# A change to a kernel

A Trainium2 kernel in Tile. Each change is traced through the code before it is run; then its result is given, and at the end why.

## The inputs

From the reference program:

~~~python
D_MODEL = 1024
BATCH = 1
SEQ = 1024
DEPTH = 1
EPS = 1e-6
POOL_WINDOWS = (2, 4, 8, 16)
N_POOL_GROUPS = len(POOL_WINDOWS)
POOL_WIDTH = D_MODEL // 2
POOL_GC = POOL_WIDTH // N_POOL_GROUPS
HEAD_DIM = 64
N_Q_HEADS = (D_MODEL // 2) // HEAD_DIM
N_KV_HEADS = 2
GROUP = N_Q_HEADS // N_KV_HEADS
ATTN_WIDTH = N_Q_HEADS * HEAD_DIM
KV_WIDTH = N_KV_HEADS * HEAD_DIM
WINDOW = 128
BLOCK = 128
NEG_INF = -1e30
ROPE_THETA = 500000.0
ROT_DIM = HEAD_DIM // 4
N_BRANCHES = 2
GATE_WIDTH = N_BRANCHES * D_MODEL
IN_SPLITS = (POOL_WIDTH, POOL_WIDTH + ATTN_WIDTH, POOL_WIDTH + ATTN_WIDTH + KV_WIDTH,
             POOL_WIDTH + ATTN_WIDTH + 2 * KV_WIDTH)
IN_WIDTH = POOL_WIDTH + ATTN_WIDTH + 2 * KV_WIDTH + GATE_WIDTH
D_FF = 4 * D_MODEL
kernel_name = "hybrid_pool_swa_sink_gated_block"
_drawn_inputs = setup_inputs
def setup_inputs(seed: int = 0) -> dict:
    key = jax.random.key(seed)
    ks = jax.random.split(key, 16)
    nrm = jax.random.normal
    f32 = jnp.float32
    def gain(k):
        return 1.0 + 0.1 * nrm(k, (DEPTH, D_MODEL), f32)
    return {
        "x": nrm(ks[0], (BATCH, SEQ, D_MODEL), f32),
        "g_mix_pre": gain(ks[1]),
        "w_in": nrm(ks[2], (DEPTH, D_MODEL, IN_WIDTH), f32) * D_MODEL ** -0.5,
        "b_in": 0.02 * nrm(ks[3], (DEPTH, IN_WIDTH), f32),
        "w_pool": nrm(ks[4], (DEPTH, N_POOL_GROUPS, POOL_GC, POOL_GC), f32) * POOL_GC ** -0.5,
        "pool_scale": 1.0 + 0.1 * nrm(ks[5], (DEPTH, POOL_WIDTH), f32),
        "attn_sinks": 0.5 * nrm(ks[6], (DEPTH, N_Q_HEADS), f32),
        "w_branch_pool": nrm(ks[7], (DEPTH, POOL_WIDTH, D_MODEL), f32) * POOL_WIDTH ** -0.5,
        "w_branch_attn": nrm(ks[8], (DEPTH, ATTN_WIDTH, D_MODEL), f32) * ATTN_WIDTH ** -0.5,
        "w_out": nrm(ks[9], (DEPTH, D_MODEL, D_MODEL), f32) * D_MODEL ** -0.5,
        "g_mix_post": gain(ks[10]),
        "g_mlp_pre": gain(ks[11]),
        "w_up": nrm(ks[12], (DEPTH, D_MODEL, D_FF), f32) * D_MODEL ** -0.5,
        "w_down": nrm(ks[13], (DEPTH, D_FF, D_MODEL), f32) * D_FF ** -0.5,
        "g_mlp_post": gain(ks[14]),
    }
def setup_inputs(seed=0):
    import zlib
    import numpy as np
    out = dict(_drawn_inputs(seed))
    spreads = {}
    factors = {'b_in': 3.3, 'attn_sinks': 8.0}
    for name, (base, spread) in spreads.items():
        noise = np.random.default_rng([zlib.crc32(name.encode()), seed]).standard_normal(out[name].shape)
        drawn = base * np.exp(spread * noise) if base else spread * noise
        out[name] = __import__('jax').numpy.asarray(drawn.astype(out[name].dtype))
    for name, factor in factors.items():
        out[name] = (out[name] * factor).astype(out[name].dtype)
    return out
~~~

## The kernel

This version passes the check below. Parts that the changes do not touch are left out, as marked.

~~~python
import numpy as np
from contextlib import ExitStack
import concourse.bass as bass
import concourse.tile as tile
from concourse import mybir
from concourse._compat import with_exitstack
F32 = mybir.dt.float32
F32R = mybir.dt.float32r
AF = mybir.ActivationFunctionType
ALU = mybir.AluOpType
AX = mybir.AxisListType
P = 128
S = 1024
D = 1024
NT = S // P
NK = D // P
EPS = 1e-6
NEG = -1e30
WINDOWS = (2, 4, 8, 16)
NH = 8
HD = 64
ROT = 16
THETA = 500000.0
F = 4096
NF = F // P
HEAD_ORDER = (0, 4, 1, 5, 2, 6, 3, 7)
PASSES = ((0, 0), (0, 1), (1, 0))
C_ID = 0
C_MASK = C_ID + P
C_COS = C_MASK + 2 * P
C_SIN = C_COS + NT * 8
C_CNT = C_SIN + NT * 8
C_N = C_CNT + 16
V_G = 0
V_BU = V_G + 8
V_BG = V_BU + 4
V_PS = V_BG + 16
V_GM = V_PS + 4
V_N = V_GM + 8
@with_exitstack
def block_kernel(ctx: ExitStack, tc, xt, x, consts, vecs, sinks, b_qkv, g_post, g_mlp_post,
# ... lines 42 to 44 left out
    cp = ctx.enter_context(tc.tile_pool(name="cp", bufs=1))
    bcp = ctx.enter_context(tc.tile_pool(name="bcp", bufs=2))
    st = ctx.enter_context(tc.tile_pool(name="st", bufs=3))
    wp = ctx.enter_context(tc.tile_pool(name="wp", bufs=6))
    sp = ctx.enter_context(tc.tile_pool(name="sp", bufs=3))
    psa_pool = tc.tile_pool(name="psa", bufs=1, space=bass.MemoryType.PSUM)
    psum = {"pool": psa_pool.__enter__(), "bufs": {"sc": 1, "at": 3, "mm": 3}}
    z_dram, u_dram = (spill[i:j] for i, j in ((0, 16), (16, 20)))
    cnt = [0]
    def nm(s):
        cnt[0] += 1
        return f"{s}_{cnt[0]}"
    def stage(shape):
        return st.tile([P] + shape, F32, tag="st", name=nm("st"))
    def wslot(shape):
        return wp.tile([P] + shape, F32R, tag="wh", name=nm("wh"))
    yp_pool = tc.tile_pool(name="yy", bufs=4, side="right")
    yy = yp_pool.__enter__()
    ga_ = ctx.enter_context(tc.tile_pool(name="ga", bufs=6))
    ap_pool = tc.tile_pool(name="ap", bufs=1)
    ap_ = ap_pool.__enter__()
    def at(tag, bufs, shape, dt=F32):
        return ap_.tile([P] + shape, dt, tag=tag, name=nm(tag), bufs=bufs)
    def bank(tag, shape=None):
        return psum["pool"].tile([P] + (shape or [512]), F32, tag=tag, name=nm(tag), bufs=psum["bufs"][tag])
    def small(n=8, tag="sm"):
        return sp.tile([P, n], F32, tag=tag, name=nm(tag))
    def flat(t):
        return t.rearrange("p a b -> p (a b)")
    def f32(ap):
        return ap.bitcast(F32)
    def split(hi, lo, src, eng=dve, first=None):
        if first is None:
            act.copy(hi, src)
        else:
            first.tensor_copy(hi, src)
        eng.tensor_tensor(lo, src, f32(hi), ALU.subtract)
# ... lines 82 to 96 left out
    ROOT_D = D ** -0.5
# ... lines 98 to 116 left out
    cst = cp.tile([P, C_N], F32, name="cst")
    vec = cp.tile([P, V_N], F32, name="vec")
    ssq = cp.tile([P, NT], F32, name="ssq")
    ms1 = cp.tile([P, NT], F32, name="ms1")
    eps_y = cp.tile([P, NT], F32, name="eps_y")
    ngain = cp.tile([P, 16], F32, name="ngain")
    cp.tile([P, 24], F32, name="room")
    snk = cp.tile([P, NH], F32, name="snk")
    nsnk = cp.tile([P, NH], F32, name="nsnk")
    r1 = cp.tile([P, NT], F32, name="r1")
    eps = cp.tile([P, 1], F32, name="eps")
    dve.memset(eps, EPS)
    pad = sp.tile([P, 32], F32, name="pad", bufs=1)
# ... lines 130 to 138 left out
    def bcast(src, n):
        t = bcp.tile([P, 1024], F32, tag="bc", name=nm("bc"))
        nc.sync.dma_start(t[:, :n], src.unsqueeze(0).broadcast_to([P, n]))
        return t
    xpool = tc.tile_pool(name="xp", bufs=16, side="right", reuse_waits="tile")
# ... lines 144 to 146 left out
    zeros = xp.tile([P, 2, 512], F32R, tag="x", name="zeros")
    dve.memset(f32(zeros[:, 0, :]), 0.0)
    def mm_q(n, k, bq):
        for j, (xh, h) in enumerate(PASSES):
            pe.matmul(bq, xs_[k][n // 4][:, xh, n % 4 * P:(n % 4 + 1) * P], wq[k][:, h, :],
                      start=k == 0 and j == 0, stop=k == NK - 1 and j == 2)
    def bkv_of(n):
        return bkv[n // 2 * 2][:, n % 2, :] if n < 4 else bkv[n][:, 0, :]
    def mm_kv(n, k, joint=False):
        for j, (xh, h) in enumerate(PASSES):
            pe.matmul(bkv_of(n), xs_[k][n // 4][:, xh, n % 4 * P:(n % 4 + 1) * P],
                      wkv[k // 2][:, h, k % 2, :], start=k == 0 and j == 0 and not (joint and n % 2),
                      stop=k == NK - 1 and j == 2 and not (joint and n % 2 == 0))
    bq01 = bank("sc", [2, 512])
    bq = {0: bq01[:, 0, :], 1: bq01[:, 1, :], 2: bank("mm"), 3: bank("mm")}
    bkv = {0: bank("at", [2, 256]), 2: bank("at", [2, 256])}
    bz = bank("mm")
    for j in range(11):
        pe.matmul(bz, zeros[:, 0, :P], zeros[:, 0, :], start=j == 0, stop=j == 10)
    def token_square(n):
        t = at("s8", 3, [D])
        nc.sync.dma_start(t, x[n])
        act.activation(t, t, AF.Square, accum_out=ssq[:, n:n + 1])
    for k in range(NK):
        xs = at("s4", 4, [S])
        ws = stage([768]) if k else ws_first
        if k < 2:
# ... lines 174 to 183 left out
        halves_ = [xp.tile([P, 2, 512], F32R, tag="x", name=nm("x")) for _ in range(2)]
        gk = vec[:, V_G + k:V_G + k + 1]
        q = wslot([2, 512]) if k < 6 else ga_.tile([P, 2, 512], F32R, tag="ga", name=nm("wq"))
        if k % 2 == 0:
            wkv.append(ga_.tile([P, 2, 2, 256], F32R, tag="ga", name=nm("wkv")))
# ... lines 189 to 207 left out
    nc.sync.dma_start(snk, sinks.unsqueeze(0).broadcast_to([P, NH]))
    bq_b = bcast(b_qkv, 768)
    dve.tensor_scalar(nsnk, snk, -1.0, None, ALU.mult)
    khi = at("khi", 1, [S], F32R)
    klo = at("klo", 1, [S], F32R)
    vs, dvs = {}, {}
    qts = {}
    tfs = {}
    def pre_qkv(n):
        tf = yy.tile([P, 1024], F32, tag="y", name=nm("y")) if n in (2, 3) else at("qkv", 3, [1024])
# ... lines 218 to 226 left out
        b = sp.tile([P, 10, 2, 8], F32, tag="rb", name=nm("rb"), bufs=1)
# ... lines 228 to 233 left out
    def split_v(src, tag, bufs):
        t = at(tag, bufs, [2, 2, HD], F32R)
        split(t[:, :, 0, :], t[:, :, 1, :], src, pool, pool)
        return t.rearrange("p a l d -> p a (l d)")
    def post_qkv(n):
        tf = tfs.pop(n)
        t = tf[:, :768].rearrange("p (h d) -> p h d", d=HD)
        if n:
            bt, bk = bank("at"), bank("at")
        else:
            b = bank("sc", [2, 512])
# ... lines 245 to 247 left out
        pe.transpose(bk[:, :P], tf[:, 512:640], ident)
        qt = at("qt", 2, [2, 512], F32R)
        split(qt[:, 0, :], qt[:, 1, :], bt)
        ks = slice(n * P, (n + 1) * P)
        split(khi[:, ks], klo[:, ks], bk[:, :P])
        qts[n] = qt
        vf = at("vf", 3, [2, HD])
        pool.tensor_copy(vf, t[:, 10:12, :])
        vfs[n] = vf
        vs[n] = split_v(vf, "v", 4)
        if n:
            dv = at("df", 1, [2, HD])
            pool.tensor_tensor(dv, vf, vfs.pop(n - 1), ALU.subtract)
            dvs[n] = split_v(dv, "dv", 3)
    scores = {}
    SCALE = HD ** -0.5
    def wide(ap):
        return ap.unsqueeze(1).unsqueeze(1).broadcast_to([P, 2, 2, P])
    def score(n, g):
# ... lines 267 to 269 left out
        if g == 0:
            scores[n] = at("s8", 3, [2, 4, P])
        s4 = scores[n][:, :, 2 * g:2 * g + 2, :]
        sb = bank("sc", [2, 2, 256])
# ... lines 274 to 283 left out
    def score_prev(n, g):
        s4, other = prev.pop((n, g))
        dve.copy_predicated(s4, wide(from_prev), other)
    def softmax_max(n):
        s8 = scores[n].rearrange("p a b k -> p (a b) k")
        nmx, es, den = (sp.tile([P, NH], F32, tag=t, name=nm(t)) for t in ("nmx", "es", "den"))
        dve.tensor_reduce(nmx, s8, AX.X, ALU.max)
        dve.scalar_tensor_tensor(nmx, nmx, -SCALE, nsnk, ALU.mult, ALU.min)
        dve.tensor_tensor(es, snk, nmx, ALU.add)
        soft[n] = s8, nmx, es, den
    def softmax_exp(n, heads):
        s8, nmx, es, den = soft[n]
        if heads[0] == 0:
            act.activation(es, es, AF.Exp)
        for h in heads:
            act.activation(s8[:, h], s8[:, h], AF.Exp, scale=SCALE, bias=nmx[:, h:h + 1], accum_out=den[:, h:h + 1])
    def softmax_scale(n):
        s8, nmx, es, den = soft.pop(n)
        dve.tensor_tensor(den, den, es, ALU.add)
        dve.reciprocal(den, den)
        dve.tensor_tensor(s8, s8, den.unsqueeze(2).broadcast_to([P, NH, P]), ALU.mult)
    probs = {}
    def attend_t(n):
        s8 = scores.pop(n)
        pt = [at("s4", 4, [NH, P], F32R) for _ in range(2)]
        for kv in range(2):
            b = bank("at", [4, P])
            for m in range(4):
                pe.transpose(b[:, m], s8[:, kv, m], ident)
            split(*(t[:, 4 * kv:4 * kv + 4] for t in pt), b)
        probs[n] = pt, None
    def attend_own(n):
        if n:
            pt = probs[n][0]
            pc = [at("s4", 4, [NH, P], F32R) for _ in range(2)]
            for t, s in zip(pc, pt):
                dve.tensor_tensor(t, f32(s), own_t.unsqueeze(1).broadcast_to([P, NH, P]), ALU.mult)
            probs[n] = pt, pc
    def attend_v(n):
        pt, pc = probs.pop(n)
        yt = yy.tile([P, 2, 4, P], F32, tag="y", name=nm("yt"))
        terms = ((vs[n - 1], pt), (dvs[n], pc)) if n else ((vs[0], pt),)
        rows = y_dram[n // 4][:, :, n % 4 * P:(n % 4 + 1) * P]
        for kv in range(2):
            yb = bank("at", [4, P])
            mms = [(v, p) for v, pp in terms for p in pp]
            for j, (v, p) in enumerate(mms):
# ... lines 331 to 336 left out
    rb = bcp.tile([P, 1024], F32, tag="bc", name="rb_all")
    def make_rb(th):
        b = bank("mm")
        for i in range(4):
            n = 4 * th + i
            pe.transpose(b[:, i * P:(i + 1) * P], r1[:, n:n + 1].broadcast_to([P, P]), ident)
        act.copy(rb[:, th * 512:(th + 1) * 512], b)
    def load_w(src, shape):
        ws = stage(shape)
        nc.sync.dma_start(ws, src)
        hi, lo = wslot(shape), wslot(shape)
        split(hi, lo, ws)
        return hi, lo
    def mm_fm(bs, whi, wlo, rhs, nk):
        for k in range(nk):
            for th in range(2):
                for hl in range(2):
                    pe.matmul(bs[th], whi[:, k, :], rhs(k, hl, th), start=k == 0 and hl == 0, stop=False)
            for th in range(2):
                pe.matmul(bs[th], wlo[:, k, :], rhs(k, 0, th), start=False, stop=k == nk - 1)
    def xr(k, hl, th):
        return xs_[k][th][:, hl, :]
    OPERAND = {1: "B11", 2: "B21", 3: "B22", 4: "T4", 5: "T1", 6: "T2", 7: "T3"}
    class Pairs:
        def __init__(self, src, big, result, close_first, close0, close1):
            self.src, self.big, self.result = src, big, result
            self.close_first, self.close0, self.close1 = close_first, close0, close1
            self.X = {n: [None] * 4 for n in OPERAND.values()}
            self.raw, self.w, self.sums, self.f0, self.b1 = {}, {}, {}, {}, {}
        def load(self, f, t=None):
            t = stage([NK, P]) if t is None else t
            nc.sync.dma_start(t, self.src[f])
            self.raw[f] = t
        def load_sums(self, p):
            if 2 * p + 1 >= self.src.shape[0]:
                return
            q = self.sums[p] = ga_.tile([P, 2, 4, P], F32, tag="ga", name=nm("ws"))
            a21 = self.src[2 * p + 1][:, :4]
            pool.dma_start(q, a21.unsqueeze(1).broadcast_to([P, 2, 4, P]))
            pool.dma_start(q[:, 1], self.src[2 * p + 1][:, 4:], accum_op=ALU.add)
            pool.dma_start(q[:, 0], self.src[2 * p][:, :4], accum_op=ALU.add)
        def load_pair(self, p, t=None):
            self.load(2 * p)
            t = stage([NK, P]) if t is None else t
            nc.sync.dma_start(t[:, :4], self.src[2 * p + 1][:, 4:])
            self.raw[2 * p + 1] = t
# ... lines 383 to 396 left out
        def prepare(self, p):
            self.load(2 * p)
            self.operand(p, 1)
            self.operand(p, 2)
        def mm(self, b, p, i, kts=range(4), after=False):
            w, xo = self.w[p, i], self.X[OPERAND[i]]
            for kt in kts:
                for j, (wh, xh) in enumerate(PASSES):
                    pe.matmul(b, w[:, wh, kt, :], xo[kt][:, xh, :], start=not after and kt == 0 and j == 0,
                              stop=kt == 3 and j == 2, skip_group_check=after)
        def m1(self, p, b, f=None):
            self.b1[p] = b
            self.mm(b, p, 1)
            self.f0[p] = self.result() if f is None else f
            act.copy(self.f0[p][:, 512:], b)
        def m2(self, p):
            b = self.b1.pop(p)
            self.mm(b, p, 2, after=True)
            self.close_first(self.f0[p][:, :512], b)
        def rest(self, p, f1, b6, b7, b5, done=(), then=None, b4=None):
            f0 = self.f0.pop(p)
            u2 = f0[:, 512:]
            if 6 not in done:
                self.mm(b6, p, 6)
            dve.tensor_tensor(u2, b6, u2, ALU.subtract)
            if p in self.b1:
                self.f0[p] = f0
                self.m2(p)
            if 7 not in done:
                self.mm(b7, p, 7)
            v7 = f1[:, 512:] if b4 is None else f1[:, :512]
            dve.tensor_tensor(v7, u2, b7, ALU.add)
            if then:
                then()
            self.mm(b5, p, 5)
            dve.tensor_tensor(f1[:, 512:], v7, b5, ALU.subtract)
            if b4 is None:
                self.mm(b7, p, 4, after=True)
                dve.tensor_tensor(f1[:, :512], u2, b7, ALU.add)
            else:
                self.mm(b4, p, 4)
                dve.tensor_tensor(v7, v7, b4, ALU.add)
            self.close1(2 * p + 1, f1)
            self.mm(b5, p, 3, after=True)
            dve.tensor_tensor(u2, b5, u2, ALU.subtract)
            self.close0(2 * p, f0)
    wu, wb = {}, {}
    late, between = [], ([], [])
    def flush(todo):
        while todo:
            todo.pop(0)()
    def ar(shape):
        return ga_.tile([P] + shape, F32R, tag="ga", name=nm("ar"))
    def load_u(gi):
        ws = stage([NK, P])
        nc.sync.dma_start(ws, w_u[gi])
        def parts():
            wu[gi] = wslot([NK, P]), wslot([NK, P])
            split(*wu[gi], ws)
        between[1].append(parts)
    def load_wb(gi):
        ws = stage([D])
        nc.sync.dma_start(ws, w_bp[gi])
        def parts():
            hi, lo = wb[gi] = wslot([D]), wslot([D])
            sc = vec[:, V_PS + gi:V_PS + gi + 1]
            act.activation(hi, ws, AF.Identity, scale=sc)
            dve.scalar_tensor_tensor(lo, ws, sc, f32(hi), ALU.mult, ALU.subtract)
        between[0].append(parts)
    def u_half(gi, th):
        if th == 0:
            ut[gi] = ga_.tile([P, S], F32, tag="ga", name=nm("u"))
# ... lines 469 to 484 left out
    def wb_half(gi, dj):
        if dj == 0:
            wt[gi] = ga_.tile([P, D], F32, tag="ga", name=nm("wt"))
# ... lines 488 to 493 left out
        def out():
            act.copy(t[:, sl], b)
            if dj == 1:
                nc.sync.dma_start(wbp_dram[:, :, gi, :].rearrange("m c n -> c m n"),
                                  t.rearrange("c (m n) -> c m n", n=P))
        between[dj].append(out)
    ut, wt, wpts, held = {}, {}, [], [False]
    def others():
        for n in range(4, NT):
# ... lines 503 to 509 left out
            if n == NT - 2:
                load_u(3)
            bkv[n] = bank("at" if n == 4 else "mm", [1, 256])
            for k in range(NK):
                mm_kv(n, k)
# ... lines 515 to 522 left out
        wpt = bcp.tile([P, 2, 4, P], F32R, tag="bc", name="wpt")
# ... lines 524 to 534 left out
    def release():
        held[0] = False
        while len(held) > 1:
            flush(between[held.pop()])
    stream = others()
    owed = [0.0]
    def fill(t):
        owed[0] += t
        while owed[0] > 0:
            c = next(stream, None)
            if c is None:
                owed[0] = 0.0
                return
            owed[0] -= c
# ... lines 549 to 562 left out
    def y_place():
        return flat(yy.tile([P, 2, 512], F32, tag="y", name=nm("t")))
    def gate_first(f, b):
        dve.tensor_tensor(f, b, rb[:, :512], ALU.mult)
    def gate_close(m, f):
        act.activation(f, f, AF.Sigmoid, bias=vec[:, V_BG + m:V_BG + m + 1])
        nc.scalar.dma_start(z_dram[m], f)
    def gate_close0(m, f):
        dve.tensor_tensor(f[:, 512:], f[:, 512:], rb[:, 512:], ALU.mult)
        gate_close(m, f)
    def gate_close1(m, f):
        dve.tensor_tensor(f, f, rb, ALU.mult)
        gate_close(m, f)
    def gate_result():
        return flat(yy.tile([P, 2, 512], F32, tag="y", name=nm("z")))
    gt = Pairs(w_g, ar, gate_result, gate_first, gate_close0, gate_close1)
    raw_x = {}
    def load_x(kt, place):
        for k in (kt, 4 + kt):
            t = place()
            nc.sync.dma_start(t, xt[k])
            raw_x.setdefault(kt, []).append(t)
# ... lines 585 to 602 left out
    LOW, HIGH = range(4), range(4, 8)
    with tc.manual_schedule(engines={mybir.EngineType.PE, mybir.EngineType.DVE, mybir.EngineType.Activation}):
# ... lines 605 to 638 left out
        for n in range(NT):
# ... lines 640 to 663 left out
            if n == 6:
                load_x(0, lambda: at("qkv", 3, [S]))
            elif n == 7:
                gt.prepare(0)
# ... lines 668 to 676 left out
        load_x(1, lambda: ga_.tile([P, S], F32, tag="ga", name=nm("xr")))
        for _ in build_gate(0, lambda: xp.tile([P, 2, 512], F32R, tag="x", name=nm("T"))):
# ... lines 679 to 681 left out
    psum["pool"] = ctx.enter_context(tc.tile_pool(name="ps", bufs=4, space=bass.MemoryType.PSUM,
                                                reuse_waits="tile"))
    psum["bufs"] = {"at": 4, "mm": 4}
    gp_pool = tc.tile_pool(name="gp", bufs=17, reuse_waits="tile")
    gp = gp_pool.__enter__()
    def g32(shape):
        return gp.tile([P] + shape, F32, tag="g", name=nm("g"))
    def gr(shape):
        return gp.tile([P] + shape, F32R, tag="g", name=nm("gr"))
    NG0, NHELD = 8, 6
    def first(p):
        gt.m1(p, bank("mm"), g32([S]) if 2 <= p < NHELD else None)
    def second(p):
        gt.m2(p)
        if p >= NHELD:
            nc.scalar.dma_start(z_dram[2 * p], gt.f0.pop(p))
    def later_builds():
        for kt in (1, 2, 3):
            yield from build_gate(kt, lambda: gr([2, 512]))
    with tc.manual_schedule(engines={mybir.EngineType.PE, mybir.EngineType.DVE, mybir.EngineType.Activation,
# ... lines 702 to 708 left out
        for p in range(NG0):
# ... lines 710 to 722 left out
            if p == 1:
                load_x(3, lambda: ga_.tile([P, S], F32, tag="ga", name=nm("xr")))
# ... lines 725 to 734 left out
    def load_attn():
        for kh in range(2):
            for th in range(2):
                ws = stage([2, 512])
                nc.sync.dma_start(ws, y_dram[th][:, 2 * kh:2 * kh + 2])
                hi = xp.tile([P, 2, 512], F32R, tag="x", name=nm("yahi"))
                lo = xp.tile([P, 2, 512], F32R, tag="x", name=nm("yalo"))
                split(hi, lo, ws)
                asp[th][kh] = (hi, lo)
    for p in range(8):
# ... lines 745 to 750 left out
        for i in (6, 7, 5, 4, 3) if p else (5, 4, 3):
            gt.operand(p, i)
        tag = "at" if p % 2 == 0 else "mm"
        gt.rest(p, gate_result(), bank(tag), bank(tag), bank(tag), then=load_attn if p == 7 else None,
                b4=None if p else bank("mm"))
    def gate_load(m):
        t = g32([S])
        nc.sync.dma_start(t, z_dram[m])
        return t
    def branch(w, rhs, z):
        whi, wlo = load_w(w, [4, P])
        bs = [bank("mm"), bank("mm")]
        mm_fm(bs, whi, wlo, rhs, 4)
        for th in range(2):
            sl = slice(th * 512, (th + 1) * 512)
            dve.tensor_tensor(z[:, sl], z[:, sl], bs[th], ALU.mult)
        return z
    def pool_part(gi):
        u = yy.tile([P, S], F32, tag="y", name=nm("d"))
        nc.sync.dma_start(u, u_dram[gi])
        for _ in pool_in(gi, u, y_place):
            pass
        hi = xp.tile([P, S], F32R, tag="x", name=nm("yphi"))
        lo = xp.tile([P, S], F32R, tag="x", name=nm("yplo"))
        split(hi, lo, u)
        ysp[gi] = hi, lo
    ysp, za = {}, []
    for m in range(8):
        za.append(branch(w_ba[m], lambda k, hl, th: asp[th][k // 2][hl][:, k % 2, :], gate_load(8 + m)))
        if m in (2, 3, 5, 6):
            pool_part({2: 1, 3: 0, 5: 2, 6: 3}[m])
    mg = []
    def merge(m, zp):
        mt = []
        for th in range(2):
            sl = slice(th * 512, (th + 1) * 512)
            (pool if m < 6 else dve).tensor_tensor(zp[:, sl], zp[:, sl], za[m][:, sl], ALU.add)
            t = ar([2, 512]) if th == 1 and 1 <= m <= 6 else gr([2, 512])
            split(t[:, 0, :], t[:, 1, :], zp[:, sl])
            mt.append(t)
        mg.append(mt)
    wos = []
    def load_wo(k, tile_):
        s_ = stage([D])
        nc.sync.dma_start(s_, w_o[k])
        hi, lo = tile_("wohi"), tile_("wolo")
        split(hi, lo, s_)
        wos.append((hi, lo))
    def wo_early(name):
        return yy.tile([P, D], F32R, tag="y", name=nm(name))
    for m in range(8):
        if m in (4, 6):
            load_wo(m // 2 - 2, wo_early)
        zp = branch(wbp_dram[m], lambda k, hl, th: ysp[k][hl][:, th * 512:(th + 1) * 512], gate_load(m))
        if m < 7:
            merge(m, zp)
    xpool.__exit__(None, None, None)
    xqpool = tc.tile_pool(name="xq", bufs=4, side="right", reuse_waits="tile")
    xq = xqpool.__enter__()
    opool = tc.tile_pool(name="wo", bufs=12, side="right", reuse_waits="tile")
    wo = opool.__enter__()
    for k in range(2, NK):
        if k == 3:
            merge(7, zp)
            gpost_b = bcast(g_post, D)
        load_wo(k, lambda name: wo.tile([P, D], F32R, tag="wo", name=nm(name)))
    def mean_sq(src_halves, junk_halves):
        a = small(2, "sq")
        for i in range(2):
            act.activation(junk_halves[i], src_halves[i], AF.Square, scale=ROOT_D, accum_out=a[:, i:i + 1])
        b = small()[:, :1]
        dve.tensor_scalar(b, a[:, 0:1], EPS, None, ALU.add)
        r = small(1, "rr")
        rsqrt_sum(r, a[:, 1:2], b)
        return r
    def halves(t):
        return t[:, :512], t[:, 512:]
    hs = [None] * NT
    obs = {}
    def out_mm(n, ks):
        th, i = n // 4, n % 4
        if n not in obs:
            tag = "at" if n in (0,) else "mm"
            obs[n] = bank(tag), bank(tag)
        for k in ks:
            for hl in range(2):
                l = mg[k][th][:, hl, i * P:(i + 1) * P]
                for whl in range(2 - hl):
                    for dj in range(2):
                        pe.matmul(obs[n][dj], l, wos[k][whl][:, dj * 512:(dj + 1) * 512],
                                  start=k == 0 and hl == 0 and whl == 0, stop=k == NK - 1 and hl == 1)
    def out_post(n):
        bs = obs.pop(n)
        xs = stage([D])
        nc.sync.dma_start(xs, x[n])
        t = (bcp.tile([P, D], F32, tag="bc", name=nm("x1")) if n == 4 else
             xq.tile([P, D], F32, tag="x1", name=nm("x1")))
        r = mean_sq(bs, halves(t))
        for dj in range(2):
            sl = slice(dj * 512, (dj + 1) * 512)
            dve.scalar_tensor_tensor(t[:, sl], bs[dj], r, gpost_b[:, sl], ALU.mult, ALU.mult)
        dve.tensor_tensor(xs, xs, t, ALU.add)
        nc.sync.dma_start(x1_dram[n], xs)
        act.activation(t, xs, AF.Identity, scale=r1[:, n:n + 1])
        hs[n] = t
    def square_x1(n):
        t = stage([D])
        nc.sync.dma_start(t, x1_dram[n])
        act.activation(t, t, AF.Square, scale=ROOT_D, accum_out=ms1[:, n:n + 1])
    def close_eps():
        dve.tensor_scalar(ms1, ms1, EPS, None, ALU.add)
        dve.tensor_tensor(eps_y, r1, r1, ALU.mult)
        dve.tensor_tensor(eps_y, eps_y, ms1, ALU.mult)
        dve.tensor_tensor(eps_y, eps_y, eps_y, ALU.mult)
        dve.tensor_scalar(eps_y, eps_y, EPS, None, ALU.mult)
    def gain(k):
        return vec[:, V_GM + k:V_GM + k + 1]
    def split_gain(t, src, k):
        act.activation(t[:, 0, :], src, AF.Identity, scale=gain(k))
        dve.scalar_tensor_tensor(t[:, 1, :], src, gain(k), f32(t[:, 0, :]), ALU.mult, ALU.subtract)
    raw = [None] * 4
    def tr_block(th, k):
        b = bank("at", [4, P])
        for i in range(4):
            pe.transpose(b[:, i, :], hs[4 * th + i][:, k * P:(k + 1) * P], ident)
        return flat(b)
    def build_first(kt, h):
        if h == 0:
            raw[kt] = g32([2, 512])
        k = 4 * h + kt
        b = tr_block(0, k)
        t = gr([2, 512])
        split_gain(t, b, k)
        act.activation(raw[kt][:, h, :], b, AF.Identity, scale=gain(k))
        X["B21" if h else "B11"][kt] = t
    def build_second(kt):
        b12, b22 = tr_block(1, kt), tr_block(1, 4 + kt)
        if kt % 2:
            tmp = stage([2, 512])
        else:
            tmp = ga_.tile([P, 2, 512], F32, tag="ga", name=nm("tt"))
        r11, r21 = raw[kt][:, 0, :], raw[kt][:, 1, :]
        t3, t2 = tmp[:, 0, :], tmp[:, 1, :]
        act.activation(t3, b12, AF.Identity, scale=gain(kt))
        dve.scalar_tensor_tensor(r11, b12, ngain[:, 8 + kt:9 + kt], r11, ALU.mult, ALU.add)
        dve.scalar_tensor_tensor(t2, b22, gain(4 + kt), r11, ALU.mult, ALU.add)
        dve.scalar_tensor_tensor(t3, b22, ngain[:, 12 + kt:13 + kt], t3, ALU.mult, ALU.add)
        dve.tensor_tensor(r21, r21, t2, ALU.subtract)
        for name, src in (("T2", t2), ("T1", r11), ("T3", t3), ("B22", b22), ("T4", r21)):
            if name == "B22":
                t = ar([2, 512])
            else:
                t = (yy.tile([P, 2, 512], F32R, tag="y", name=nm(name)) if kt == 0 else
                     fp.tile([P, 2, 512], F32R, tag="T", name=nm(name)))
            if name == "B22":
                split_gain(t, src, 4 + kt)
            else:
                split(t[:, 0, :], t[:, 1, :], src)
            X[name][kt] = t
    def up_close_first(f, b):
        act.activation(f, b, AF.Relu)
    f_odd = {}
    def up_close0(m, f):
        act.activation(f[:, 512:], f[:, 512:], AF.Relu)
        act.activation(f, f, AF.Square)
        def store():
            g = f_odd.pop(m + 1)
            t = g32([2, 512])
            s4 = bcp.tile([P, 1024], F32, tag="bc", name=nm("s4"))[:, :512]
            dve.tensor_tensor(t[:, 0, :], f[:, 512:], g[:, 512:], ALU.add)
            dve.tensor_tensor(t[:, 1, :], t[:, 0, :], f[:, :512], ALU.subtract)
            dve.tensor_tensor(f[:, 512:], f[:, :512], f[:, 512:], ALU.subtract)
            dve.tensor_tensor(s4, g[:, :512], t[:, 1, :], ALU.subtract)
            fd = f_dram[m // 2]
            q = nc.sync if m < NF - 2 else nc.scalar
            q.dma_start(fd[:, 4:6, :], t)
            q.dma_start(fd[:, 0:2, :], f.rearrange("p (a b) -> p a b", b=512))
            q.dma_start(fd[:, 6, :], s4)
        stores.append(store)
    stores = []
    def flush():
        while stores:
            stores.pop()()
    def up_close1(m, f):
        act.activation(f, f, AF.Relu)
        act.activation(f, f, AF.Square)
        f_odd[m] = f
        nc.scalar.dma_start(f_dram[m // 2][:, 2:4, :], f.rearrange("p (a b) -> p a b", b=512))
    def up_big(shape):
        return xq.tile([P] + shape, F32R, tag="x1", name=nm("wx"))
    up = Pairs(w_up, up_big, lambda: g32([S]), up_close_first, up_close0, up_close1)
    X = up.X
    for ks in (range(NK - 1), range(NK - 1, NK)):
        out_mm(0, ks)
        out_mm(1, ks)
    out_post(0)
    out_post(1)
    for n in range(2, NT):
        if n == 5:
            for k in range(NK):
                out_mm(n, (k,))
                build_first(k // 2, k % 2)
        else:
            out_mm(n, range(NK))
        out_post(n)
        if n == 5:
            for p in range(3):
                up.prepare(p)
    opool.__exit__(None, None, None)
    fpool = tc.tile_pool(name="fp", bufs=12, side="right", reuse_waits="tile")
    fp = fpool.__enter__()
    gfin_b = bcast(g_mlp_post, D)
    NP = NF // 2
    NF0 = 6
    A_OF = {1: 0, 7: 1, 2: 2, 4: 3, 5: 4, 6: 5, 3: 6}
    B_OF = {"B11": (0, 0), "B12": (0, 1), "B21": (1, 0), "B22": (1, 1)}
    NS = NF // 4
    w_rows = w_dn.rearrange("(s k h) p n -> s h p k n", k=2, h=2)
    f_rows = f_dram.rearrange("(s k) p c n -> s c p k n", k=2)
    early_raw, opers = {}, {}
    def f_block(c, s_):
        return f_rows[s_, c]
    def w_block(name, s_):
        h, dj = B_OF[name]
        return w_rows[s_, h][:, :, dj * 512:(dj + 1) * 512]
    up.prepare(3)
    up.prepare(4)
    up.load_sums(0)
    up.load_pair(0)
    up.load_sums(1)
    def first_kt(kt):
        up.mm(b6, 0, 6, (kt,))
        up.mm(b7, 0, 7, (kt,))
    for p in range(3):
        up.m1(p, bank("mm"))
    build_second(0)
    up.m2(0)
    up.m1(3, bank("mm"))
    build_second(1)
    up.m2(1)
    up.m1(4, bank("mm"))
    up.prepare(5)
    up.operand(0, 6)
    b6, b7 = bank("at"), bank("at")
    build_second(2)
    up.m2(2)
    for i in (7, 5, 4, 3):
        up.operand(0, i)
    up.m2(4)
    up.m1(5, bank("mm"))
    first_kt(0)
    build_second(3)
    up.m2(3)
    first_kt(1)
    up.m2(5)
    first_kt(2)
    first_kt(3)
    up.load_pair(1, g32([NK, P]))
    up.load_sums(2)
    up.rest(0, ga_.tile([P, S], F32, tag="ga", name="f1_first"), b6, b7, bank("at"), done=(6, 7),
            b4=bank("mm"))
    for p in range(1, NP):
        first = p < NF0
        for i in (6, 7, 5, 4, 3) if first else (1, 6, 2, 7, 5, 4, 3):
            up.operand(p, i)
        tag = "at" if p % 2 == 0 else "mm"
        if p == NP - 1:
            for s_, (ft, wt) in ((0, (stage([2, 512]), stage([2, 512]))), (1, (stage([2, 512]), g32([2, 512]))),
                                 (2, (g32([2, 512]), g32([2, 512])))):
                nc.sync.dma_start(ft, f_block(A_OF[1], s_))
                nc.sync.dma_start(wt, w_block("B11", s_))
                early_raw[s_] = ft, wt
            fo = wslot([2, 512]), wslot([2, 512])
            split(*fo, early_raw[0][0])
            wo_ = gr([2, 512]), gr([2, 512])
            split(*wo_, early_raw[0][1])
            opers[1, 0] = fo, wo_
        if p < NP - 1:
            up.load_pair(p + 1, g32([NK, P]))
        up.load_sums(p + 2)
        if 4 <= p < 4 + NT:
            square_x1(p - 4)
        elif p == 4 + NT:
            close_eps()
        if not first:
            up.m1(p, bank(tag))
        flush()
        up.rest(p, g32([S]), bank(tag), bank(tag), bank(tag))
    flush()
    fpool.__exit__(None, None, None)
    gp_pool.__exit__(None, None, None)
    xqpool.__exit__(None, None, None)
    yp_pool.__exit__(None, None, None)
    rpool = tc.tile_pool(name="rp", bufs=24, side="right", reuse_waits="tile")
    rp = rpool.__enter__()
    dl = ctx.enter_context(tc.tile_pool(name="dl", bufs=16, reuse_waits="tile"))
    def acc4(name):
        return [dl.tile([P, 512], F32, tag="acc", name=nm(name), bufs=16) for _ in range(4)]
    def raw_tile():
        return dl.tile([P, 2, 512], F32, tag="raw", name=nm("raw"), bufs=4)
    sq = sp.tile([P, 2, NT], F32, tag="fsq", name="fsq", bufs=1)
    rr = sp.tile([P, NT], F32, tag="frr", name="frr", bufs=1)
    junk = dl.tile([P, 512], F32, tag="junk", name="junk", bufs=1)
    res, xf = {}, {}
    def resident(name, s_):
        t = rp.tile([P, 2, 512], F32, tag="w", name=nm(name))
        nc.sync.dma_start(t, w_block(name, s_))
        res[name, s_] = t
    def streamed(name, s_):
        t = raw_tile()
        nc.sync.dma_start(t, w_block(name, s_))
        return t
    def operands(i, s_):
        if i == 1 and s_ in early_raw:
            ft, wt = early_raw[s_]
        else:
            ft = raw_tile()
            nc.sync.dma_start(ft, f_block(A_OF[i], s_))
            if i == 1:
                resident("B11", s_)
                if s_ - 3 in early_raw:
                    resident("B11", s_ - 3)
                wt = res["B11", s_]
            elif i == 5:
                resident("B12", s_)
                wt = res["B11", s_]
                dve.tensor_tensor(wt, res["B12", s_], wt, ALU.subtract)
            elif i == 2:
                wt = streamed("B21", s_)
            elif i == 3:
                resident("B22", s_)
                wt = res["B22", s_]
            elif i == 6:
                wt = res["B11", s_]
                dve.tensor_tensor(wt, res["B22", s_], wt, ALU.subtract)
            elif i == 7:
                wt = res["B12", s_]
                dve.tensor_tensor(wt, res["B22", s_], wt, ALU.subtract)
            else:
                wt = streamed("B21", s_)
                dve.tensor_tensor(wt, wt, res["B11", s_], ALU.subtract)
        fo = wslot([2, 512]), wslot([2, 512])
        split(*fo, ft)
        wo_ = ar([2, 512]), ar([2, 512])
        split(*wo_, wt)
        opers[i, s_] = fo, wo_
    def down_mm(i, s_, bs, after, order):
        for s2, k2, t in order:
            fo, wo_ = opers[i, s2]
            for j, (fh, wh) in enumerate(PASSES):
                pe.matmul(bs[t], fo[fh][:, k2, t * P:(t + 1) * P], wo_[wh][:, k2, :],
                          start=not after and s2 == 0 and k2 == 0 and j == 0,
                          stop=s2 == NS - 1 and k2 == 1 and j == 2, skip_group_check=after)
    def fin_sq(n, dj, v):
        act.activation(junk, v, AF.Square, scale=ROOT_D, accum_out=sq[:, dj, n:n + 1])
    def fin_gain(dj, o, v):
        dve.tensor_tensor(o, v, gfin_b[:, dj * 512:(dj + 1) * 512], ALU.mult)
    def fin_half(n, dj, v):
        fin_sq(n, dj, v)
        fin_gain(dj, v, v)
    def load_x1(n):
        t = rp.tile([P, 2, 512], F32, tag="w", name=nm("xf"))
        nc.sync.dma_start(flat(t), x1_dram[n])
        xf[n] = t
    def add_eps(ns, dj):
        dve.tensor_tensor(sq[:, dj, ns], sq[:, dj, ns], eps_y[:, ns], ALU.add)
    def fin_out(n, hv):
        if n not in xf:
            t = stage([2, 512])
            nc.sync.dma_start(flat(t), x1_dram[n])
            xf[n] = t
        for dj in (1, 0):
            o = xf[n][:, dj, :]
            dve.scalar_tensor_tensor(o, hv[dj][n % 4], rr[:, n:n + 1], o, ALU.mult, ALU.add)
            (nc.scalar if dj and n == NT - 1 else nc.sync).dma_start(out[n][:, dj * 512:(dj + 1) * 512], o)
    PRODUCTS = (1, 5, 2, 3, 6, 7, 4)
    LATE = 3
    steps = [(i, s_) for i in PRODUCTS for s_ in range(NS)]
    u, v, c11, c12 = acc4("u"), acc4("v"), acc4("c11"), acc4("c12")
    banks = {}
    AHEAD = 2
    for j in range(1, AHEAD):
        operands(*steps[j])
    for j, (i, s_) in enumerate(steps):
        if j + AHEAD < len(steps):
            operands(*steps[j + AHEAD])
        if s_ == 0 and i not in (2, 3):
            tag = "mm" if i in (5, 7) else "at"
            banks[i] = [bank(tag) for _ in range(4)]
        bs = banks[{2: 1, 3: 5}.get(i, i)]
        if i != 4 or s_ < NS - LATE:
            down_mm(i, s_, bs, i in (2, 3), [(s_, k2, t) for k2 in range(2) for t in range(4)])
            if s_ < NS - 1:
                continue
        elif s_ < NS - 1:
            continue
        for t in range(4):
            if i == 1:
                act.copy(u[t], bs[t])
            elif i == 5:
                act.copy(v[t], bs[t])
            elif i == 2:
                act.copy(c11[t], bs[t])
                fin_half(t, 0, c11[t])
            elif i == 3:
                act.copy(c12[t], bs[t])
            elif i == 6:
                dve.tensor_tensor(u[t], u[t], bs[t], ALU.add)
                dve.tensor_tensor(c12[t], c12[t], u[t], ALU.add)
                dve.tensor_tensor(v[t], v[t], u[t], ALU.add)
                fin_half(t, 1, c12[t])
            elif i == 7:
                dve.tensor_tensor(v[t], v[t], bs[t], ALU.add)
                dve.tensor_tensor(u[t], u[t], bs[t], ALU.add)
                fin_half(4 + t, 1, v[t])
            else:
                n = 4 + t
                down_mm(i, s_, bs, False, [(s2, k2, t) for s2 in range(NS - LATE, NS) for k2 in range(2)])
                dve.tensor_tensor(u[t], u[t], bs[t], ALU.add)
                fin_sq(n, 0, u[t])
                fin_gain(0, c11[t], u[t])
                rsqrt_sum(rr[:, n:n + 1], sq[:, 0, n:n + 1], sq[:, 1, n:n + 1])
                fin_out(n, (c11, v))
        if i == 7:
            add_eps(slice(4, NT), 1)
            for n in range(4, NT):
                load_x1(n)
        if i == 6:
            add_eps(slice(0, 4), 1)
            rsqrt_sum(rr[:, 0:4], sq[:, 0, 0:4], sq[:, 1, 0:4], 4)
            for n in range(4):
                fin_out(n, (c11, c12))
    rpool.__exit__(None, None, None)
def _layout(inputs):
    a = {k: np.asarray(v) for k, v in inputs.items()}
    f = np.float32
    c = np.ascontiguousarray
    w_in, b_in = a["w_in"][0], a["b_in"][0]
    q = w_in[:, 512:1024].reshape(D, NH, HD)[:, HEAD_ORDER, :].reshape(D, 512)
    bq = b_in[512:1024].reshape(NH, HD)[list(HEAD_ORDER)].reshape(512)
    def fm(w, nm_):
        kk = w.shape[0] // P
        return c(w.reshape(kk, P, nm_, P).transpose(2, 1, 0, 3))
    x = a["x"][0]
    consts = np.zeros((P, C_N), f)
    consts[:, C_ID:C_ID + P] = np.eye(P, dtype=f)
    consts[:, C_MASK:C_MASK + P] = np.triu(np.ones((P, P), f), 1)
    consts[:, C_MASK + P:C_MASK + 2 * P] = np.triu(np.ones((P, P), f))
    inv = f(THETA) ** (-np.arange(0, ROT, 2, dtype=f) / f(ROT))
    ang = np.arange(S, dtype=f)[:, None] * inv[None, :].astype(f)
    for col, t in ((C_COS, np.cos(ang)), (C_SIN, np.sin(ang))):
        consts[:, col:col + NT * 8] = t.reshape(NT, P, 8).transpose(1, 0, 2).reshape(P, NT * 8)
    consts[:, C_CNT:C_CNT + 16] = (f(1.0) / np.arange(1, 17, dtype=f))[None, :]
    vecs = np.concatenate([
        a["g_mix_pre"][0].reshape(8, P).T,
        b_in[:512].reshape(4, P).T,
        b_in[1280:].reshape(16, P).T,
        a["pool_scale"][0].reshape(4, P).T,
        a["g_mlp_pre"][0].reshape(8, P).T,
    ], axis=1)
    return [
        ("xt", c(x.T).reshape(NK, P, S)),
        ("x", x.reshape(NT, P, D)),
        ("consts", consts),
        ("vecs", c(vecs)),
        ("sinks", c(a["attn_sinks"][0])),
        ("b_qkv", c(np.concatenate([bq, b_in[1024:1280]]))),
        ("g_post", a["g_mix_post"][0]),
        ("g_mlp_post", a["g_mlp_post"][0]),
        ("w_qkv", c(np.concatenate([q, w_in[:, 1024:1280]], axis=1)).reshape(NK, P, 768)),
        ("w_u", fm(w_in[:, :512], 4)),
        ("w_g", fm(w_in[:, 1280:], 16)),
        ("w_pool", c(a["w_pool"][0].transpose(2, 0, 1))),
        ("w_bp", a["w_branch_pool"][0].reshape(4, P, D)),
        ("w_ba", fm(a["w_branch_attn"][0].reshape(NH, HD, D)[list(HEAD_ORDER)].reshape(512, D), 8)),
        ("w_o", a["w_out"][0].reshape(NK, P, D)),
        ("w_up", fm(a["w_up"][0], NF)),
        ("w_dn", a["w_down"][0].reshape(NF, P, D)),
    ]
def kernel(**inputs):
    import concourse.bacc as bacc
    from concourse.bass_utils import run_bass_kernel_spmd
    nc = bacc.Bacc("TRN2", target_bir_lowering=False, num_devices=1, dynamic_dma_scratch_size=1024)
    arrays, args = {}, []
    for name, arr in _layout(inputs):
        arrays[f"in_{name}_dram"] = np.ascontiguousarray(arr)
        args.append(nc.dram_tensor(f"in_{name}_dram", arr.shape, F32, kind="ExternalInput").ap())
    x1 = nc.dram_tensor("x1_dram", (NT, P, D), F32, kind="Internal").ap()
    spill = nc.dram_tensor("spill_dram", (20, P, S), F32, kind="Internal").ap()
    yd = nc.dram_tensor("y_dram", (2, P, 4, 512), F32, kind="Internal").ap()
    wbp = nc.dram_tensor("wbp_dram", (8, P, 4, P), F32, kind="Internal").ap()
    fd = nc.dram_tensor("f_dram", (NF // 2, P, 7, 512), F32, kind="Internal").ap()
    out = nc.dram_tensor("out_0_dram", (NT, P, D), F32, kind="ExternalOutput").ap()
# ... lines 1244 to 1248 left out
~~~

## The check

Each version is built for the chip and then run in the instruction-level simulator with its race detector on. The run must end, and the outputs must be finite and agree with the reference within bounds. A version can fail by a data race, a semaphore race, a deadlock, NaN or inf, wrong values, a read of memory that it has not written, or a refusal by the build. The simulator fills memory that was never written with NaN and refuses most reads of bytes that still belong to an earlier tile. Tile gives a tile its slot at its first write; tiles of one tag take their slots in the order in which the code first writes them, while other ready work may be reordered; a deadlock over slots is found when the kernel is built.

## Change 1, to the kernel above

~~~diff
--- before.py
+++ after.py
@@ -959,7 +959,6 @@
     opool.__exit__(None, None, None)
     fpool = tc.tile_pool(name="fp", bufs=12, side="right", reuse_waits="tile")
     fp = fpool.__enter__()
-    gfin_b = bcast(g_mlp_post, D)
     NP = NF // 2
     NF0 = 6
     A_OF = {1: 0, 7: 1, 2: 2, 4: 3, 5: 4, 6: 5, 3: 6}
@@ -1007,7 +1006,7 @@
     first_kt(3)
     up.load_pair(1, g32([NK, P]))
     up.load_sums(2)
-    up.rest(0, ga_.tile([P, S], F32, tag="ga", name="f1_first"), b6, b7, bank("at"), done=(6, 7),
+    up.rest(0, bcp.tile([P, S], F32, tag="bc", name="f1_first"), b6, b7, bank("at"), done=(6, 7),
             b4=bank("mm"))
     for p in range(1, NP):
         first = p < NF0
@@ -1037,6 +1036,7 @@
         flush()
         up.rest(p, g32([S]), bank(tag), bank(tag), bank(tag))
     flush()
+    gfin_b = bcast(g_mlp_post, D)
     fpool.__exit__(None, None, None)
     gp_pool.__exit__(None, None, None)
     xqpool.__exit__(None, None, None)
~~~

### Trace

1. Hunks in order.
   - Hunk 1 removes `gfin_b = bcast(g_mlp_post, D)` after `fp` is opened: one tile of tag "bc" (pool `bcp`, bufs=2, 4 KiB per partition) and one sync-queue DMA.
   - Hunk 2 moves `f1_first` from `ga_` (tag "ga", 6 slots) to `bcp` tag "bc"; `[P, S]` F32 is 4 KiB, the same size as the other "bc" tiles.
   - Hunk 3 puts the `gfin_b` broadcast after the last `flush()`, before `fpool`, `gp_pool`, `xqpool` and `yp_pool` close.

2. Is `gfin_b` read anywhere before its new place? The only printed reader is `fin_gain`, defined after the pools close and first called by `fin_half(t, 0, c11[t])` at product 2. `bcast` writes `t[:, :n]` with n = D = 1024, so the whole tile is written. Tile orders that DMA before the DVE multiply. The name is bound in the enclosing function before `fin_gain` runs. Closed.

3. Tag "bc" in first-write order near the change is `gpost_b`, `x1` for n = 4 (`hs[4]`), `f1_first`, fifteen or more `s4`, `gfin_b`. Before the change it was `gpost_b`, `hs[4]`, `gfin_b`, then `s4`. Call the slot of `gpost_b` A and the slot of `hs[4]` B. A frees after `out_post(7)`, the last multiply by `gpost_b[:, sl]`. B frees after `build_second(3)`, whose `tr_block(1, 7)` is the last transpose of `hs[4]`.

4. Can `f1_first` get a slot? Its first write in `rest(0)` is `dve.tensor_tensor(v7, u2, b7, ALU.add)` with `v7 = f1[:, :512]`, because b4 is given. `out_post(7)` is earlier in the code and depends on nothing in `rest(0)`. Slot A is available, with B following after `build_second(3)`.

5. First trips over `f1_first`.
   - `rest(0)` writes `f1[:, :512]`, then `f1[:, 512:]` from `v7` and b5, then adds b4 into v7. Both halves are written before `close1(1, f1)`.
   - `up_close1` squares it, sets `f_odd[1] = f`, and stores it by scalar DMA.
   - `up_close0(0, f0)` appends `store`, which runs at `flush()` in the p = 1 trip, before `up.rest(1, ...)`.
   - That store allocates `s4` while `f1_first` is still needed: `dve.tensor_tensor(s4, g[:, :512], t[:, 1, :], ALU.subtract)` reads g = `f1_first`.
   
   Could that wait on itself? It needs a second slot, and B is free by then, since `build_second(3)` precedes `rest(0)`. With two slots for exactly two live tiles, there is no cycle.

6. Next trip, p = 2: the store for m = 2 allocates another `s4`. Slot A is released once the scalar DMA of `f1_first` and the three reads of g in store 0 end. None of those depends on store 2. A middle trip, p = 8, has one or two `s4` in rotation, each released by `q.dma_start(fd[:, 6, :], s4)`. Formerly one slot was pinned by `gfin_b`; now two rotate.

7. End: the store from `rest(15)` (m = 30) runs at the last `flush()`, with its DMA on the scalar queue because `m < NF - 2` is false. `gfin_b` then takes the slot of the m = 28 `s4`, whose store is on sync and earlier in code. Could the sync DMA for `gfin_b` block its own release? It waits for earlier stores, which wait for work on `rest(14)` and `rest(15)`. No later sync DMA is needed for that. `bcp` belongs to `ctx`, so `gfin_b` survives the closing pools. No "bc" tile is allocated after it in the printed lines.

8. The "ga" tag loses one tile. Its order there was `sums[0]`, `sums[1]`, the `tt` and B22 tiles, `sums[2]`, `f1_first`, `sums[3]`. With four B22 tiles resident through all products, two slots remain for sums. Previously `f1_first` had to wait for `sums[1]`; now `sums[2]` needs only `sums[0]` to be released, by the operands of p = 0 (partly left out: `operand`). `sums[3]` follows the release of `sums[1]`, with one fewer tile ahead of it. The demand falls, so no new wait arises.

9. Operand legality: `f1_first` is SBUF F32, written by DVE with one PSUM input per instruction (`u2` with b7, `v7` with b5, `v7` with b4). The Trainium skill's PSUM page allows at most one PSUM tensor input for VectorE, so this holds. No matmul reads it. Its DMA view `p (a b) -> p a b` with b = 512 gives `[P, 2, 512]`, matching `f_dram[0][:, 2:4, :]`. SBUF size is unchanged, as both pools are fixed by slot count and largest tile, and `f1_first` is 4 KiB like their other tiles.

10. Are the values the same? The formulas are untouched; only locations and DMA time move. The scalar DMA and DVE reads of `f1_first` are both reads, and the reuse of A waits for both as accessors of that tile.

11. The riskiest access is the p = 1 `s4` write while `f1_first` is alive; it closes by slot B, freed with `build_second(3)`. The late `gfin_b` closes by its first read in product 2. The forecast is that the version passes, with residual doubt in the partly unseen `operand` and in scheduling.

Verdict before the run: it passes the check (chance of passing: 93 in 100).

### Result

The version passed the check. It also gave the right result on a Trainium2 chip.

## Why change 1 passed

A near version deadlocked:

~~~text
DeadlockException: Deadlock detected!
Tile s4_843_5065 (needed by I-5069, InstTensorTensor from kernel.py::923) is waiting for a slot of tag 'bc' of pool 'bcp' (bufs=2); all of that tag's slots are held by bc_764_4609, f1_first_4990.
Tile ws_898_5495 (needed by I-5496, InstDMACopy from kernel.py::375) is waiting for a slot of tag 'ga' of pool 'ga' (bufs=6); all of that tag's slots are held by ar_787_4709, ar_797_4768, ar_813_4841, ar_827_4932, ws_869_5276, ws_883_5384.
[cut]
~~~

From that version to this one:

~~~diff
--- before.py
+++ after.py
@@ -960,5 +960,4 @@
     fpool = tc.tile_pool(name="fp", bufs=12, side="right", reuse_waits="tile")
     fp = fpool.__enter__()
-    gfin_b = bcast(g_mlp_post, D)
     NP = NF // 2
     NF0 = 6
@@ -1038,4 +1037,5 @@
         up.rest(p, g32([S]), bank(tag), bank(tag), bank(tag))
     flush()
+    gfin_b = bcast(g_mlp_post, D)
     fpool.__exit__(None, None, None)
     gp_pool.__exit__(None, None, None)
~~~

The riskiest place is the first `store`, run by `flush()` in the p = 1 trip. It needs a "bc" slot for `s4` at `dve.tensor_tensor(s4, g[:, :512], t[:, 1, :], ALU.subtract)`. That same instruction reads g, which is `f1_first`, so `f1_first` cannot be released before `s4` has a slot. Tag "bc" of `bcp` has two slots, so the other one must be free.

In this version it is. `gpost_b` is last read by `out_post(7)` and `hs[4]` is last transposed in `build_second(3)`, both ahead of the store. Moving `gfin_b = bcast(g_mlp_post, D)` behind the last `flush()` leaves one slot for `f1_first` and one for `s4`.

The near version kept that line early. Its message says `s4_843_5065` waits while the slots are held by `bc_764_4609`, likely `gfin_b`, and `f1_first_4990`. `gfin_b` stays live until `fin_gain`, so `s4` could only wait for a tile that its own instruction reads. The "ga" wait in the message is likely a consequence.

The rule, from the code and the message: an instruction's output tile cannot wait for the slot of a tile that this instruction still reads. The late `gfin_b` is written before `fin_gain` reads it, and `bcp` is still open.

The trace in hindsight. Step 5 decided it: it asked whether `s4` could wait on itself and closed that with the second slot, freed by `build_second(3)`. Together with the removal in step 1, this is what the near version lacked.

Step 6 is false where it says "the three reads of g in store 0": `store` reads g twice, `g[:, 512:]` and `g[:, :512]`. The slot argument does not change.

Step 8 rested on left-out lines of `operand` for the release of the sums tiles. The result settles that doubt for this build, and the doubt about scheduling, since no slot deadlock arose.

To carry over. When a tile moves into a tag with few slots, list the tiles of that tag that stay live across each later first write, above all when the writing instruction reads the moved tile; a long-lived constant in that tag can take the slot that is needed.
